# A change to a kernel

A Trainium2 kernel in raw Bass. Each change is traced through the code before it is run; then its result is given, and at the end why.

## The inputs

From the reference program:

~~~python
D_MODEL = 1024
BATCH = 1
SEQ = 256
DEPTH = 2
CHUNK = 64
N_MIXERS = 2
N_CONV_LAYERS = (DEPTH + 1) // 2
N_MLA_LAYERS = DEPTH // 2
D_FF = 2816
FFN_RES_WEIGHT = 0.5
CONV_WIDTH = 31
N_HEADS = 8
QK_NOPE = 128
QK_ROPE = 64
V_HEAD = 128
Q_LORA = 512
KV_LORA = 256
ROPE_THETA = 10000.0
Q_BLOCK = 128
RMS_EPS = 1e-6
POS_OFFSET_MAX = 65536
DEPTH_2 = 1
GRID_W = 64
CTX_LEN = 256
HG_HEADS = 4
HG_DK = 128
HG_DV = 128
HG_KEY = HG_HEADS * HG_DK
HG_VAL = HG_HEADS * HG_DV
HG_CHUNK = 64
ATT_HEADS = 8
ATT_KV_HEADS = 2
ATT_HEAD_DIM = 64
ATT_GROUPS = ATT_HEADS // ATT_KV_HEADS
ATT_Q = ATT_HEADS * ATT_HEAD_DIM
ATT_KV = ATT_KV_HEADS * ATT_HEAD_DIM
ROPE_AXIS_DIM = ATT_HEAD_DIM // 2
N_EXPERTS = 16
EC_CAPACITY_FACTOR = 2
EXPERT_FF = 1024
IN_SPLITS = (HG_KEY, HG_KEY, HG_KEY, HG_VAL, HG_VAL, ATT_Q, ATT_KV, ATT_KV, D_MODEL, D_MODEL)
IN_COLS = 3 * HG_KEY + 2 * HG_VAL + ATT_Q + 2 * ATT_KV + 2 * D_MODEL
N_MOD = 6
NORM_EPS = 1e-6
_drawn_inputs = setup_inputs
def setup_inputs(seed=0):
    out = dict(first_inputs(seed))
    for name, value in second_inputs(seed + 1).items():
        if name != "x":
            out[name + "_2"] = value
    return out
def setup_inputs(seed=0):
    import zlib
    import numpy as np
    out = dict(_drawn_inputs(seed))
    spreads = {}
    factors = {'ffn_norm1': 4.048,
     'mix_norm': 3.57,
     'ffn_norm2': 4.658,
     'conv_norm': 3.602,
     'mla_q_norm': 8.0,
     'mla_kv_norm': 8.0,
     'ctx_2': 4.542,
     'b_mod_2': 3.941,
     'norm2_g_2': 3.02,
     'hg_norm_g_2': 4.694,
     'q_norm_g_2': 8.0,
     'k_norm_g_2': 8.0}
    for name, (base, spread) in spreads.items():
        noise = np.random.default_rng([zlib.crc32(name.encode()), seed]).standard_normal(out[name].shape)
        drawn = base * np.exp(spread * noise) if base else spread * noise
        out[name] = __import__('jax').numpy.asarray(drawn.astype(out[name].dtype))
    for name, factor in factors.items():
        out[name] = (out[name] * factor).astype(out[name].dtype)
    return out
~~~

## The kernel

This version passes the check below. Parts that the changes do not touch are left out, as marked.

~~~python
from contextlib import ExitStack
import numpy as np
import concourse.bass as bass
from concourse import mybir
F32 = mybir.dt.float32
F32R = mybir.dt.float32r
I32 = mybir.dt.int32
U8 = mybir.dt.uint8
BF16 = mybir.dt.bfloat16
ALU = mybir.AluOpType
ACT = mybir.ActivationFunctionType
AX_X = mybir.AxisListType.X
# ... lines 13 to 15 left out
T = 256
TT = T // P
FF = 2816
# ... lines 19 to 21 left out
FF_CHUNK = 256
FF_STEPS = FF // FF_CHUNK
# ... lines 24 to 26 left out
UKV_KEYS, UKV_VALUES, ROPE_BANK = 2, ((4, 0), (4, 7)), 5
# ... lines 28 to 35 left out
EXPERTS, CAP, EFF = 16, 32, 1024
# ... lines 37 to 39 left out
STREAM = [("ffn0", 33), ("pw1", 8), ("mod_conv", 4), ("pw2", 1), ("mod_more", 4), ("pw2_end", 3), ("mod_gap", 2),
# ... lines 41 to 43 left out
FIRST = {}
_at = 0
for _name, _n in STREAM:
    FIRST[_name] = _at
# ... lines 48 to 54 left out
SPLIT = ("ffn0", "pw1", "pw2", "pw2_end", "ffn1", "ffn2", "ffn3")
# ... lines 56 to 63 left out
X_PIECES = {"ffn0": 4, "pw1": 4, "pw2": 4, "ffn1": 4, "ffn2": 4, "mla": 4, "mla_q": 1, "mla_kv": 1, "ffn3": 4,
            "merged": 4}
X_BEFORE = {name: sum(list(X_PIECES.values())[:i]) for i, name in enumerate(X_PIECES)}
NORMS = ("ffn0", "conv_in", "conv_out", "context", "ffn1", "ffn2", "mla", "mla_q", "mla_kv", "ffn3", "tokens", "final1")
NORM = {name: i + 1 for i, name in enumerate(NORMS)}
SQ_PIECES = {name: 4 if name in ("conv_out", "tokens") else 0 if name == "final1" else 1 for name in NORMS}
SQ_ALL = sum(SQ_PIECES.values())
SQ_BEFORE = {name: sum(SQ_PIECES[m] for m in NORMS[:i]) for i, name in enumerate(NORMS)}
# ... lines 72 to 155 left out
def build(nc, x, positions, ffn_norm1, ffn1_w1, ffn1_w3, ffn1_w2, mix_norm, ffn_norm2, ffn2_w1, ffn2_w3, ffn2_w2,
# ... lines 157 to 168 left out
    with ExitStack() as ctx:
# ... lines 170 to 172 left out
        def sem(name):
            if name not in sems:
                sems[name] = ctx.enter_context(nc.semaphore(name))
            return sems[name]
        ps = ctx.enter_context(nc.psum_tensor("banks", [P, 8, 512], F32))
# ... lines 178 to 191 left out
        squares = sb("squares", [P, KD, 2 * T])
# ... lines 193 to 241 left out
        x_split = split_tensor("x_split", [P, 2, KD, T], ROWS_AT)
# ... lines 243 to 279 left out
        def tap_room(j):
            if j in (2, 3):
                room = arena[:, ARENA - 2048 + 1024 * (j - 2):ARENA - 2048 + 1024 * (j - 1)]
            elif j in (4, 5):
                return squares[:, 4 * (j - 4):4 * (j - 4) + 4, T:2 * T]
# ... lines 285 to 301 left out
        gated_r = nc.alloc_sbuf_tensor_at("gated_r", [P, KD, 256], F32R, offset=gated_at)
        tail_r = split_tensor("tail_r", [P, KD, 256], TAIL_AT)
        mla_x = split_tensor("mla_x", [P, 2, KD, T], 12 * T)
        lat_lo, lat_hi = split_tensor("lat_lo", [P, 6, T], 0), split_tensor("lat_hi", [P, 6, T], 33 * T)
        o_hi, o_lo = squares_r[:, :, 0:T], split_tensor("o_lo", [P, MLA_HEADS, T], 33 * T)
        def mla_room(name, j):
# ... lines 308 to 313 left out
            return gated_r[:, 0:4, :] if (name, j) == ("mla_a", 3) else gated_r[:, :, :]
# ... lines 315 to 343 left out
        x_hi = nc.alloc_sbuf_tensor_at("x_hi", [P, KD, 2 * T], F32R, offset=ring_at + 4 * (4 * SLOT + 16))
        x_rest = nc.alloc_sbuf_tensor_at("x_rest", [P, KD, 2 * T], F32R, offset=xn_at)
        w_rest = nc.alloc_sbuf_tensor_at("w_rest", [P, 4, KD, 256], F32R, offset=ring_at)
        w_gates = split_tensor("w_gates", [P, 2, SLOT], gates_at + 16)
        w_roots = nc.alloc_sbuf_tensor_at("w_roots", [P, KD, P], F32R, offset=roots_at)
# ... lines 349 to 354 stand in the diff
            if s == 19:
                return w_roots[:, :, :] if o == 0 else w_gates[:, 1, 1024:2048].rearrange("p (k c) -> p k c", k=KD)
            return w_hi(s)[:, :, o * P:o * P + P]
        def w_lo_half(s, o):
# ... lines 359 to 365 stand in the diff
        q_lvl = log_f.rearrange("p a t -> p (a t)").rearrange("p (r h t) -> p r h t", r=2, h=HG_HEADS)
        k_lvl = log_b.rearrange("p a t -> p (a t)").rearrange("p (r h t) -> p r h t", r=2, h=HG_HEADS)
# ... lines 368 to 414 left out
        GROUP = 4
# ... lines 416 to 429 left out
        squares_flat = squares[:, :, :].rearrange("p k t -> p (k t)")
# ... lines 431 to 458 left out
        x_banks = banks(0, 4).rearrange("p (k t) -> p k t", t=T)
# ... lines 460 to 477 left out
        PROJ = [("q", 0), ("q", 1), ("ff", 2), ("ff", 3), ("fb", 4), ("fb", 5), ("i", 6), ("i", 7), ("g", 8), ("g", 9),
                ("aq", 10), ("aq", 11), ("ak", 12), ("av", 12)] + [("ga", 13 + i) for i in range(4)] + \
# ... lines 480 to 482 left out
        LATER = 3
        EARLY = len(PROJ) - LATER
        LATER_BANK = (1, 6, 7)
        def proj_bank(step):
            if step >= EARLY:
                return LATER_BANK[step - EARLY]
            return 2 * (step % PAIRS) if step < EARLY - 1 else 5
# ... lines 490 to 492 left out
        def _(sp):
# ... lines 494 to 501 left out
            for half in range(2):
                c = slice(512 * half, 512 * half + 512)
# ... lines 504 to 525 left out
            def ffn(f):
                n0 = FIRST[f"ffn{f}"]
                w1, w3, w2 = w_ffn[f]
                def up(n, w, c, more):
                    wait_free(sp, n, more)
                    src = w.rearrange("(k p) (s c) -> s p k c", p=P, c=FF_CHUNK)[bass.ds(c, 1)]
                    sp.dma_start(slot(n).rearrange("p (k c) -> p k c", k=KD),
                                 src.rearrange("o p k c -> p (o k) c")).then_inc(slot_full[PLACE[n]], 16)
# ... lines 534 to 538 left out
                if f == 0:
                    for half, arrived in ((0, sem("first_half_in")), (1, slot_full[PLACE[n0]])):
                        c = slice(P * half, P * half + P)
                        sp.dma_start(slot(n0).rearrange("p (k c) -> p k c", k=KD)[:, :, c],
                                     w1.rearrange("(k p) c -> p k c", p=P)[:, :, c]).then_inc(arrived, 16)
                else:
                    up(n0, w1, 0, 0)
                up(n0 + 1, w3, 0, 0)
# ... lines 547 to 549 left out
                for c in range(first):
                    n = n0 + 2 + 3 * c
                    up(n, w1, c + 1, 0)
                    if n == SLOTS - 1:
                        small_inputs()
                    up(n + 1, w3, c + 1, 0)
                    down(n + 2, c, 0)
                with sp.Fori(0, (FF_STEPS - 1 - first) // 2) as i:
                    for j in range(first, first + 2):
                        n = n0 + 2 + 3 * j
                        up(n, w1, 2 * i + (1 + j), 6 * i)
                        up(n + 1, w3, 2 * i + (1 + j), 6 * i)
                        down(n + 2, 2 * i + j, 6 * i)
                down(n0 + 32, FF_STEPS - 1, 0)
# ... lines 564 to 632 left out
            sp.wait_ge(sem("hg_normed"), 1)
# ... lines 634 to 675 left out
        def _(pe):
            mm = pe.matmul
            def done(ins):
                ins.then_inc(slot_free, 1)
# ... lines 680 to 707 left out
            def sum_squares(m, k_tiles, n, bank, first=0, weights=None, at=0):
                per = k_tiles // SQ_PIECES[m]
                for i in range(k_tiles):
                    if i % per == 0:
                        pe.wait_ge(sem("squares_ready"), SQ_BEFORE[m] + i // per + 1)
                    w = ones[:, 0:P] if weights is None else weights[:, i:i + 1].to_broadcast([P, P])
                    last = mm(ps[:, bank, 0:n], w, squares[:, first + i, at:at + n],
# ... lines 715 to 720 left out
            def ffn(f):
                n0 = FIRST[f"ffn{f}"]
                steps = FF_STEPS * f
                def norm_sums():
                    pe.wait_ge(sem("squares_added"), f + 1 + f // 3)
                    if f == 3:
                        pe.wait_ge(sem("mod_copied"), MOD_SUM["last"])
                    for k in range(2):
                        last = mm(ps[:, 7, 0:T], ones[:, 0:P], squares[:, k, 0:T], start=(k == 0), stop=(k == 1))
                    last.then_inc(sem("sumsq_ready"), 1)
# ... lines 731 to 734 left out
                def up(n, bank, more, first=False, between=None):
                    for o in range(2):
                        if o == 1 and between is not None:
                            between()
                        wait_split(n, o, more)
                        for k in range(KD):
                            if first and o == 0 and k % 2 == 0:
                                if f > 0:
                                    clear(k // 2)
                                wait_x(f"ffn{f}", k // 2 + 1)
                            last = mm3(ps[:, bank, o * T:o * T + T], n, o, k, lambda part: x_split[:, part, k, :],
                                       start=(k == 0), stop=(k == KD - 1))
                        last.then_inc(half_done, 1)
# ... lines 748 to 757 left out
                        last.then_inc(half_done, 1)
                up(n0, 4, 0, first=True)
                if f == 0:
                    pe.wait_ge(sem("consts_in"), 16)
# ... lines 762 to 770 stand in the diff
                with pe.Fori(0, FF_STEPS // 2) as i:
                    for j in range(2):
                        n = n0 + 2 + 3 * j
                        b = 4 + (1 + j) % 2
                        up(n, b, 6 * i)
                        up(n + 1, b + 2, 6 * i)
                        down(n + 2, j, 6 * i, 2 * i)
                down(n0 + 32, FF_STEPS - 1, 0, 0, final=True)
            def split_product(n, bank, between=None):
                for o in range(2):
                    if o == 1 and between is not None:
                        between()
# ... lines 783 to 801 left out
            def added_sums(count, bank, at=0):
                pe.wait_ge(sem("conv_added"), count)
                for k in range(2):
                    last = mm(ps[:, bank, 0:T], ones[:, 0:P], squares[:, k, at:at + T], start=(k == 0), stop=(k == 1))
                last.then_inc(sem("sumsq_ready"), 1)
            def conv_sums(first, start=False, stop=False):
                for k in (first, first + 1):
                    last = mm(ps[:, 6, 0:T], ones[:, 0:P], squares[:, k, 0:T], start=(start and k == first),
                              stop=(stop and k == first + 1))
                return last
            def square_product(name, n_slots, src, bank0=0, k_tiles=KD, half_cols=256, halves=None):
                for j in range(n_slots):
# ... lines 814 to 816 left out
                    for o in range(per):
                        tile = j * per + o
                        for k in range(k_tiles):
                            if halves is not None and tile == 0 and k % 4 == 0:
                                pe.wait_ge(sem(halves), k // 4 + 1)
# ... lines 822 to 834 left out
            for j in range(KD):
# ... lines 836 to 840 left out
                else:
                    split_product(n, j % 4, between=(lambda: added_sums(1, 4)) if j == 1 else None)
            def mod_product(pair, cond, bank, first=True, last=True):
                for half in range(2):
                    n = MOD_PAIR[pair] + half
                    wait_full(pe, n)
                    for g in range(4):
                        ins = mm(ps[32 * g:32 * g + 32, bank, :], cond[:, 2 * (pair % 4) + half, :],
                                 slot(n)[:, 512 * g:512 * g + 512], start=(first and half == 0), stop=(last and half == 1))
                    done(ins)
# ... lines 851 to 884 left out
            pe.wait_ge(sem("squares_ready"), SQ_BEFORE["conv_out"] + 4)
            conv_sums(0)
            pe.wait_ge(sem("squares_ready"), SQ_BEFORE["conv_out"] + 5)
# ... lines 888 to 891 left out
            for j in range(4):
                if j == 0:
                    first_product(pw2_slot(j), 0, "pw2", [(0, 0), (1, 0), (0, 1), (1, 1), (2, 0), (2, 1), (3, 0), (3, 1)])
                else:
                    split_product(pw2_slot(j), j, between=(lambda: added_sums(3, 4, at=T)) if j == 1 else None)
# ... lines 897 to 906 left out
            def mla_norm_sums():
                pe.wait_ge(sem("squares_added"), 4)
                for k in range(2):
                    last = mm(ps[:, 4, 0:T], ones[:, 0:P], squares[:, k, 0:T], start=(k == 0), stop=(k == 1))
                last.then_inc(sem("sumsq_ready"), 1)
            mod_product(6, cond_late, 5, last=False)
            for j in range(3):
                hi, lo = mla_room("mla_a", j), mla_place("mla_a", j, ring_r)
                for o in range(2):
                    wait_part("mla_a", j, o)
                    c = slice(o * P, o * P + P)
# ... lines 918 to 1055 left out
            def hg_round(r):
# ... lines 1057 to 1062 left out
                        q = hg_q if r == ROUND_DIAG else q_lvl[:, r % 2]
                        last = mm(ps[:, 6 + s, hd * P:hd * P + P], k_lvl[:, r % 2, hd, s * P:s * P + P],
                                  q[:, hd, t * P:t * P + P], start=True, stop=True)
# ... lines 1066 to 1072 stand in the diff
                if PAIRS <= step < EARLY:
                    pe.wait_ge(sem("proj_taken"), step - PAIRS + 1)
                if step == 0:
# ... lines 1076 to 1087 left out
                if name == "i":
                    wait_rest(s, 1)
                    lo = w_rest[:, PLACE[n], :, :]
                    for t in range(4):
                        for k in range(KD):
                            tokens = slice(t * P, t * P + P)
                            for part, (x_, w_) in enumerate(((x_hi, w_hi(s)), (x_hi, lo), (x_rest, w_hi(s)))):
                                last = mm(ps[:, b + t // 2, (t % 2) * T:(t % 2) * T + T], x_[:, k, tokens], w_[:, k, :],
                                          start=(k == 0 and part == 0), stop=(k == KD - 1 and part == 2))
                    done(last)
                    return
# ... lines 1099 to 1105 stand in the diff
                    for k in range(KD):
                        if step == 1 and o == 0 and k == 4:
                            pe.wait_ge(sem("x_parts"), 4)
                        hi, lo = w_hi_half(s, o)[:, k, :], w_lo_half(s, o)[:, k, :]
                        mm(out_, hi, x_hi[:, k, rows], start=(k == 0), stop=False)
                        mm(out_, hi, x_rest[:, k, rows], start=False, stop=False)
# ... lines 1112 to 1118 stand in the diff
                if step == 1:
                    turn_mod(mod_rows_late[:, 1, :], "final", 7, 0)
                if step == 2:
                    pe.wait_ge(sem("squares_added"), 6)
                    for k in range(2):
                        last = mm(ps[:, 6, 0:T], ones[:, 0:P], squares[:, k, 0:T], start=(k == 0), stop=(k == 1))
# ... lines 1125 to 1131 left out
            pe.wait_ge(sem("proj_taken"), EARLY - 2)
# ... lines 1133 to 1141 left out
            pe.wait_ge(sem("proj_taken"), EARLY)
# ... lines 1143 to 1155 left out
            project(EARLY)
# ... lines 1157 to 1179 left out
            pe.wait_ge(sem("proj_taken"), EARLY + 1)
            for c in range(2):
                last = mm(ps[:, c, :], ones[:, 0:P], o_sq[:, 2 * c:2 * c + 2, :].rearrange("p a t -> p (a t)"),
                          start=True, stop=True)
            last.then_inc(sem("pe_mark"), 1)
# ... lines 1185 to 1191 stand in the diff
                if i >= 2:
                    pe.wait_ge(sem("att_exp"), 2 * (i - 1))
                for half in range(2):
                    rows = slice(64 * half, 64 * half + 64)
# ... lines 1196 to 1198 left out
            def att_turn(i):
                pe.wait_ge(sem("att_p"), i + 1)
                pe.wait_ge(sem("proj_taken"), EARLY + LATER)
# ... lines 1202 to 1207 left out
            def att_values(i):
                pair, t = i // TT, i % TT
                pe.wait_ge(sem("att_pt"), 2 * i + 2)
                v = slice((pair // 2) * ATT_HD, (pair // 2) * ATT_HD + ATT_HD)
                c = (pair % 2) * T + t * P
                for b in range(4):
                    for half in range(2):
                        last = mm(ps[64 * half:64 * half + 64, 4 + pair // 2, c:c + P], att_v[:, b, v],
# ... lines 1216 to 1225 stand in the diff
                    att_values(i - 3)
            pe.wait_ge(sem("att_exp"), 2 * PAIR_UNITS)
# ... lines 1228 to 1268 left out
            def row_sums(square, first=False, stop=False):
                for t in range(TT):
                    last = mm(ps[:, 5 + t, 0:1], square[:, t * P:t * P + P], ones[:, 0:1], start=first, stop=stop)
# ... lines 1272 to 1307 left out
            for a in range(2):
                pe.wait_ge(sem("squares_ready"), SQ_ALL + 4 + a)
# ... lines 1310 to 1367 left out
            def expert(e):
                group, own = e // GROUP, slice((e % GROUP) * CAP, (e % GROUP) * CAP + CAP)
# ... lines 1370 to 1390 left out
                for m in range(2):
                    for j in range(4):
                        if e == 0 and m == 0:
                            pe.wait_ge(sem("x_exp_taken"), j + 1)
                        product(m, j, lambda k: x_exp[:, k, own])
# ... lines 1396 to 1401 left out
                for k in range(4):
                    for half in range(2):
                        own = ident.rearrange("p (j half s) -> p half j s", half=2, s=CAP)[:, half, :, :]
                        last = mm(ps[64 * half:64 * half + 64, 7, 64 * k:64 * k + 64],
                                  hid_e.rearrange("p (c i) -> p i c", i=4)[:, k, :], own, start=True, stop=True)
# ... lines 1407 to 1415 left out
                for t in range(TT):
                    for half in range(2):
                        rows_ = slice(64 * half, 64 * half + 64)
# ... lines 1419 to 1430 left out
        def _(act):
            fn = act.activation
            act.wait_ge(sem("gains_ready"), 1)
            def square(src, first, n):
                k_tiles = src.shape[1]
                fn(squares[:, first:first + k_tiles, 0:n], src, ACT.Square).then_inc(sem("squares_ready"), 1)
            def square_pieces(before):
                fn(small[:, 28:29], eps_col[:, 0:1], ACT.Sqrt)
                for piece in range(4):
                    act.wait_ge(sem("h_updated"), before + piece + 1)
                    square(h[:, 2 * piece:2 * piece + 2, :], 2 * piece, T)
# ... lines 1442 to 1459 left out
            def start_products(n0, gain, updates, norm, bank):
                if n0 not in (FIRST["ffn0"], FIRST["ffn1"]):
# ... lines 1462 to 1464 left out
                elif n0 == FIRST["ffn2"]:
                    wait_done(act, FIRST["ffn1"] + 31)
                elif n0 - 1 in HALF:
                    wait_done(act, n0 - 2)
                for k in range(KD):
                    if n0 == FIRST["ffn0"]:
# ... lines 1471 to 1475 left out
                    elif k % 2 == 0:
                        act.wait_ge(sem("h_updated"), 4 * (updates - 1) + k // 2 + 1)
                    src = x_banks[:, k, :] if n0 == FIRST["ffn0"] else h[:, k, :]
                    ins = fn(x_split[:, 0, k, :], src, ACT.Copy, scale=gain[:, k:k + 1])
                    if k % 2 == 1:
                        ins.then_inc(sem("x_hi"), 1)
# ... lines 1482 to 1493 stand in the diff
                split_hi(n0 + 2, 0)
                root(norm, bank, D)
            def ffn(f, gain):
                n0 = FIRST[f"ffn{f}"]
                steps = FF_STEPS * f
# ... lines 1499 to 1515 left out
                with act.Fori(0, FF_STEPS // 2 - 1) as i:
                    chunk(0, i)
                    chunk(1, i)
                chunk(FF_STEPS - 3, 0)
                chunk(FF_STEPS - 2, 0, last=True)
                split_hi(n0 + 32, 1, columns=False)
                hidden_hi(FF_STEPS - 1, 0)
            def gains(name, layer):
                return vec_a[:, ROWS_A[name] + KD * layer:ROWS_A[name] + KD * layer + KD]
            def shift(m, c, half, row=0):
                for k in range(KD):
# ... lines 1527 to 1529 left out
                    ins = fn(o, o, ACT.Identity, bias=mod[:, row + k, c:c + 1])
                    if k % 2 == 1:
                        ins.then_inc(sem("modulated"), 1)
# ... lines 1533 to 1560 left out
            def square_pair(pair):
                if pair > 0:
                    act.wait_ge(sem("taps_copied"), pair)
                square(conv_acc[:, 2 * pair:2 * pair + 2, :], 2 * pair, T)
# ... lines 1565 to 1573 left out
            fn(squares[:, :, T:2 * T], ctx_rows, ACT.Square).then_inc(sem("squares_ready"), 1)
# ... lines 1575 to 1583 left out
                fn(x_g, x_g, ACT.Silu).then_inc(sem("x_hi"), 1)
# ... lines 1585 to 1609 left out
            for k in range(KD):
                if k % 2 == 0:
                    act.wait_ge(sem("h_updated"), 4 * 3 + k // 2 + 1)
                ins = fn(mla_x[:, 0, k, :], h[:, k, :], ACT.Copy, scale=gains("mix_norm", 1)[:, k:k + 1])
                if k % 2 == 1:
                    ins.then_inc(sem("x_hi"), 1)
            square(h[:, :, :], 0, T)
# ... lines 1617 to 1620 left out
            square(latent[:, 0:4, :], 0, T)
# ... lines 1622 to 1625 left out
            fn(lat_hi[:, 0:4, :], latent_n[:, 0:4, :], ACT.Copy).then_inc(sem("x_hi"), 1)
            act.wait_ge(sem("root_applied"), KD // 2 + 2)
            square(latent[:, 4:6, :], 4, T)
# ... lines 1629 to 1631 left out
            fn(lat_hi[:, 4:6, :], latent_n[:, 4:6, :], ACT.Copy).then_inc(sem("x_hi"), 1)
# ... lines 1633 to 1638 left out
            def take_keys(j):
                wait_done(act, FIRST["ukv"] + j)
                fn(k_nope[:, 4 * j:4 * j + 4, :].rearrange("p a t -> p (a t)"), banks(UKV_KEYS, 2), ACT.Copy)
                for t in range(TT):
                    ins = fn(v_tok[:, t, 4 * j:4 * j + 4, :].rearrange("p a v -> p (a v)"), ps[:, UKV_VALUES[j][t], :], ACT.Copy)
                ins.then_inc(sem("ukv_taken"), 1)
# ... lines 1645 to 1680 left out
            ffn(3, gains("ffn_norm2", 1))
            square_pieces(4 * 5)
# ... lines 1683 to 1689 stand in the diff
                    fn(w_hi_half(s, o), w_in_half(s, o), ACT.Copy).then_inc(sem("w_hi_ready"), 1)
            split_in(1)
# ... lines 1692 to 1698 left out
            split_in(2)
# ... lines 1700 to 1703 left out
            def taken(step):
                name, s = PROJ[step]
                b = proj_bank(step)
                if name == "ak":
# ... lines 1708 to 1714 left out
                elif name in ("ff", "fb"):
# ... lines 1716 to 1718 left out
                elif name == "i":
                    last = fn(hg_v[:, :, 256 * i:256 * i + 256].rearrange("p (b t) c -> p b t c", b=2),
                              two.rearrange("p b (t c) -> p b t c", c=256), ACT.Copy)
                elif name == "g":
                    last = fn(hg_gate[:, 2 * i:2 * i + 2, :].rearrange("p a t -> p (a t)"), one, ACT.Silu)
                elif name == "aq":
                    last = fn(att_q[:, 2 * i:2 * i + 2, :].rearrange("p a t -> p (a t)"), one, ACT.Copy)
                elif name == "ak":
# ... lines 1727 to 1729 left out
                elif name == "av":
                    last = fn(att_v.rearrange("p b c -> p (b c)"), one, ACT.Copy)
                else:
# ... lines 1733 to 1743 stand in the diff
                    dr, log = (0, log_f) if step == 3 else (1, log_b)
                    act.wait_ge(sem("proj_taken"), step + 1)
# ... lines 1746 to 1757 left out
                if step == 16:
                    act.wait_ge(sem("round_scores"), ROUNDS)
                    fn(att_sq[:, 0:4 * T], att_q.rearrange("p a t -> p (a t)"), ACT.Square)
                    fn(att_sq[:, 4 * T:8 * T], att_k.rearrange("p a t -> p (a t)"), ACT.Square
# ... lines 1762 to 1773 left out
            split_in(19)
            taken(EARLY)
            split_in(20)
            act.wait_ge(sem("pe_mark"), PE_MARK["hg_out"])
            fn(o_sq.rearrange("p a t -> p (a t)"), banks(2, 2), ACT.Square).then_inc(sem("hg_sq_ready"), 1)
# ... lines 1779 to 1782 left out
            fn(o_flat, banks(0, 2), ACT.Ln, bias=eps_col[:, 0:1], scale=1.0 / P).then_inc(sem("hg_log"), 1)
            act.wait_ge(sem("hg_log"), 1)
            fn(o_flat, o_flat, ACT.Exp, scale=-0.5).then_inc(sem("hg_rstd"), 1)
            taken(EARLY + 1)
# ... lines 1787 to 1801 left out
            for i in range(PAIR_UNITS + 2):
# ... lines 1803 to 1806 left out
                if i == 1:
                    taken(EARLY + 2)
# ... lines 1809 to 1813 left out
            def merged_round(piece):
                act.wait_ge(sem("merged_ready"), piece + 1)
                own = slice(2 * piece, 2 * piece + 2)
                fn(merged_hi[:, own, :], merged[:, own, :], ACT.Copy).then_inc(sem("x_hi"), 1)
# ... lines 1818 to 1821 left out
            act.wait_ge(sem("hg_normed"), 1)
# ... lines 1823 to 1831 left out
            for piece in range(3):
# ... lines 1833 to 1837 left out
                fn(h_sq if piece == 0 else h_sq_next, h[:, 2 * piece:2 * piece + 2, :], ACT.Square
                   ).then_inc(sem("squares_ready"), 1)
            act.wait_ge(sem("squares_added"), 8)
            for a in range(2):
                act.wait_ge(sem("h_updated"), 4 * 7 + a)
                fn(h_sq_next[:, a, :], h[:, KD - 2 + a, :], ACT.Square).then_inc(sem("squares_ready"), 1)
# ... lines 1844 to 1866 left out
            for j in range(4):
                act.wait_ge(sem("x_exp_product"), j + 1)
                for k in (2 * j, 2 * j + 1):
                    ins = modulated_rows(k, ps[:, 5 + j % 2, (k % 2) * P:(k % 2) * P + P])
                ins.then_inc(sem("x_exp_taken"), 1)
            spread_of(0)
            for e in range(EXPERTS):
# ... lines 1874 to 1879 left out
                if e % GROUP == GROUP - 1 and not final:
                    group = e // GROUP + 1
                    for k in range(KD):
                        if k % 4 == 0:
                            act.wait_ge(sem("x_exp_product"), 4 + 2 * (group - 1) + k // 4 + 1)
                        ins = modulated_rows(k, ps[:, 4 + k // 4, (k % 4) * P:(k % 4) * P + P])
                        if k % 4 == 3:
                            ins.then_inc(sem("x_exp_taken"), 1)
# ... lines 1888 to 1891 left out
            for t in range(TT):
                act.wait_ge(sem("moe_out"), t + 1)
                fn(xn_flat[:, t * D:t * D + D], banks(2 * t, 2), ACT.Square,
# ... lines 1895 to 1899 left out
        def _(dve):
            steps = [0]
            def step(ins):
                ins.then_inc(sem("dve_step"), 1)
# ... lines 1904 to 1930 left out
                dve.wait_ge(sem("x_hi"), X_BEFORE[name] + g + 1)
# ... lines 1932 to 1934 left out
            def add_squares(own):
                step(dve.tensor_tensor(own[:, 0:4], own[:, 0:4], own[:, 4:8], ALU.add))
                settle()
                dve.tensor_tensor(own[:, 0:2], own[:, 0:2], own[:, 2:4], ALU.add).then_inc(sem("conv_added"), 1)
            def split_lo(n, o, columns=True, more_halves=0):
                dve.wait_ge(sem("half_hi"), HALF[n] + o + 1 + more_halves)
                if o == 1 and n >= 1 and n - 1 not in HALF:
                    dve.wait_ge(slot_free, n)
                ins = dve.tensor_tensor(half_part(n, o, 1), half_slot(n, o, columns), half_part(n, o, 0).bitcast(F32),
                                        ALU.subtract)
                ins.then_inc(sem("half_split") if o == 0 else slot_free, 1)
            def split_lo_slot(n, columns=True):
                for o in range(2):
                    split_lo(n, o, columns)
            def gains(name, layer=0):
                return vec_a[:, ROWS_A[name] + KD * layer:ROWS_A[name] + KD * layer + KD]
            def update(factor, after, slots=None, f=None, los_last=False, rows=x_split):
                def lo(piece):
                    dve.wait_ge(sem("x_hi"), X_BEFORE[after[0]] + piece + 1)
                    for k in (2 * piece, 2 * piece + 1):
                        ins = dve.scalar_tensor_tensor(rows[:, 1, k, :], h[:, k, :], after[1][:, k:k + 1],
                                                       rows[:, 0, k, :].bitcast(F32), ALU.mult, ALU.subtract)
                    ins.then_inc(sem("x_split_ready"), 1)
                for piece in range(4):
                    if factor is not None:
                        if slots is not None:
                            wait_done(dve, slots(piece))
                        elif piece < 3:
# ... lines 1963 to 1981 left out
                dve.wait_ge(sem("mod_copied"), MOD_SUM[summed] - 1)
                dve.tensor_tensor(rows, ps[:, bank, :], rows, ALU.add).then_inc(sem("mod_copied"), 1)
# ... lines 1984 to 1995 stand in the diff
                split_lo(n0 + 2, 0)
                root(f"ffn{f}")
                scale = rstd[:, 0:T].unsqueeze(1).to_broadcast([P, 2, T])
# ... lines 1999 to 2004 left out
                def combine(n, c, more_halves, more):
                    wait_done(dve, n, more_halves)
                    scaled(c, hidden[:, c % 2, :, :], 6).then_inc(sem("up_scaled"), 1)
                    dve.wait_ge(sem("up_scaled"), done + c + 1 + more)
                    dve.wait_ge(sem("silu_ready"), done + c + 1 + more)
                    flat = hidden[:, c % 2, :, :].rearrange("p k t -> p (k t)")
                    dve.tensor_tensor(flat, silu_gate[:, c % 2, :], flat, ALU.mult).then_inc(sem("hidden_ready"), 1)
                    dve.wait_ge(sem("hid_hi"), done + c + 1 + more)
                    dve.tensor_tensor(hid_split[:, c % 2, 1, :, :], hidden[:, c % 2, :, :],
                                      hid_split[:, c % 2, 0, :, :].bitcast(F32), ALU.subtract
                                      ).then_inc(sem("hid_split_ready"), 1)
                def chunk(j, i, last=False):
                    n = n0 + 2 + 3 * j
                    split_lo(n, 1, True, 12 * i)
                    combine(n - 1 - (j > 0), j, 12 * i, 2 * i)
                    for s in (1, 2):
                        for o in range(2):
                            split_lo(n + s, o, s < 2, 12 * i)
                    split_lo(n + 3, 0, not last, 12 * i)
                    gate(n, 1 + j, 12 * i, 2 * i)
                gate(n0, 0, 0, 0)
                with dve.Fori(0, FF_STEPS // 2 - 1) as i:
                    chunk(0, i)
# ... lines 2028 to 2035 stand in the diff
                    split_lo(after_slot, 0)
                elif after_slot is not None:
                    split_lo_slot(after_slot)
                update(0.5, after, f=f, rows=rows)
                if after_slot == FIRST["ffn2"]:
                    split_lo(after_slot, 1)
            dve.wait_ge(sem("gains_ready"), 1)
            for piece in range(4):
                if piece == 2:
                    split_lo(FIRST["ffn0"], 0)
                dve.wait_ge(sem("x_hi"), X_BEFORE["ffn0"] + piece + 1)
                for k in (2 * piece, 2 * piece + 1):
                    ins = dve.scalar_tensor_tensor(x_split[:, 1, k, :], x_banks[:, k, :], gains("ffn_norm1", 0)[:, k:k + 1],
                                                   x_split[:, 0, k, :].bitcast(F32), ALU.mult, ALU.subtract)
                ins.then_inc(sem("x_split_ready"), 1)
            split_lo(FIRST["ffn0"], 1)
            for piece in range(4):
                dve.tensor_copy(h[:, 2 * piece:2 * piece + 2, :], x_banks[:, 2 * piece:2 * piece + 2, :]
                                ).then_inc(sem("h_loaded"), 1)
            ffn(0, after_slot=FIRST["pw1"], after=("pw1", gains("mix_norm", 0)))
            dve.wait_ge(sem("h_updated"), 4 * 1)
            split_lo(FIRST["pw1"] + 1, 0)
            dve.wait_ge(sem("squares_ready"), SQ_BEFORE["conv_in"] + 1)
            add_squares(squares[:, :, 0:T])
            split_lo(FIRST["pw1"] + 1, 1)
            split_lo(FIRST["pw1"] + 2, 0)
            root("conv_in")
            split_lo(FIRST["pw1"] + 2, 1)
# ... lines 2064 to 2100 left out
            def taps(*runs):
                for i in range(max(last - first for j, first, last in runs)):
                    for j, first, last in runs:
# ... lines 2104 to 2115 left out
                        ins = dve.scalar_tensor_tensor(acc, u, w_dw[:, j, w:w + 1], acc, ALU.mult, ALU.add)
                        if w < CONV_W - 1:
                            step(ins)
                            tap_done[j] = steps[0]
                        else:
                            ins.then_inc(sem("conv_done"), 1)
# ... lines 2122 to 2126 left out
            split_lo(FIRST["pw1"] + 5, 0)
            glu(1)
            split_lo(FIRST["pw1"] + 5, 1)
# ... lines 2130 to 2133 left out
            split_lo(FIRST["pw1"] + 7, 0)
            glu(2)
            split_lo(FIRST["pw1"] + 7, 1)
# ... lines 2137 to 2145 left out
            before = SQ_BEFORE["conv_out"]
            dve.wait_ge(sem("squares_ready"), before + 2)
            dve.tensor_tensor(squares[:, 2:4, 0:T], squares[:, 2:4, 0:T], squares[:, 4:6, 0:T], ALU.add
# ... lines 2149 to 2152 left out
            for g in range(4):
                for k in (2 * g, 2 * g + 1):
                    ins = dve.scalar_tensor_tensor(x_in[:, k, :], conv_acc[:, k, :], gains("conv_norm")[:, k:k + 1],
                                                   rstd[:, 0:T], ALU.mult, ALU.mult)
                ins.then_inc(sem("piece_normed"), 1)
# ... lines 2158 to 2161 left out
            add_squares(squares[:, :, T:2 * T])
            split_lo(pw2_slot(2), 0)
            root("context", T)
            split_lo(pw2_slot(2), 1)
# ... lines 2166 to 2199 left out
            split_lo(FIRST["ffn1"], 0)
            update(1.0, ("ffn1", gains("ffn_norm2", 0)), pw2_slot, los_last=True)
            split_lo(FIRST["ffn1"], 1)
# ... lines 2203 to 2208 left out
            dve.wait_ge(sem("squares_ready"), SQ_BEFORE["mla"] + 1)
            step(dve.tensor_tensor(squares[:, 0:4, 0:T], squares[:, 0:4, 0:T], squares[:, 4:8, 0:T], ALU.add))
            settle()
            dve.tensor_tensor(squares[:, 0:2, 0:T], squares[:, 0:2, 0:T], squares[:, 2:4, 0:T], ALU.add
# ... lines 2213 to 2221 left out
                dve.wait_ge(sem("x_hi"), X_BEFORE[name] + 1)
# ... lines 2223 to 2271 left out
            for half in range(2):
                rows = slice(64 * half, 64 * half + 64)
# ... lines 2274 to 2310 left out
            split_lo(FIRST["ffn3"], 0)
            update(1.0, ("ffn3", gains("ffn_norm2", 1)), lambda piece: FIRST["mla_o"] + piece)
            split_lo(FIRST["ffn3"], 1)
# ... lines 2314 to 2316 left out
            def rest_in(s):
                for o in range(2):
                    dve.wait_ge(sem("w_hi_ready"), MLA_ALL + 2 * s - 1 + o)
                    dve.tensor_tensor(w_lo_half(s, o), w_in_half(s, o), w_hi_half(s, o).bitcast(F32), ALU.subtract
                                      ).then_inc(sem("w_rest_ready"), 1)
# ... lines 2322 to 2325 left out
            rest_in(1)
            for g in range(4):
# ... lines 2328 to 2331 left out
                rest_x(g + 1, slice(2 * g, 2 * g + 2), slice(T, 2 * T))
            for g in range(2):
                rest_x(g + 5, slice(4 * g, 4 * g + 4), slice(0, T))
            rest_in(2)
            mod_add(11, mod_rows_late[:, 1, :], 5, "final")
            own = squares[:, :, 0:T]
            step(dve.tensor_tensor(own[:, 0:4], own[:, 0:4], own[:, 4:8], ALU.add))
            settle()
            dve.tensor_tensor(own[:, 0:2], own[:, 0:2], own[:, 2:4], ALU.add).then_inc(sem("squares_added"), 1)
            rest_in(3)
# ... lines 2342 to 2345 left out
            rest_in(4)
# ... lines 2347 to 2361 left out
            for dr, (key, log) in enumerate(((key_f, log_f), (key_b, log_b))):
                rest_in(5 + 2 * dr)
# ... lines 2364 to 2370 left out
                if dr == 0:
                    rest_in(6)
            settle()
            def halves(a, h_):
# ... lines 2375 to 2377 left out
            def decay_args(r_):
                h_ = half_of[r_]
                n = T // (2 * h_)
                for dr in range(2):
                    run = pre_x[:, dr, :, 1 - dr:1 - dr + T]
                    left, right = halves(run, h_)
                    d_left, d_right = halves(decay[:, r_ % 2, dr], h_)
# ... lines 2385 to 2389 left out
            def decayed(r_):
# ... lines 2391 to 2399 left out
                q_l, q_r = halves(q_out, h_)
                k_l, k_r = halves(k_out, h_)
                src_l, src_r = halves(hg_q, h_)
                kf_l, _ = halves(key_f[:, :, T:2 * T], h_)
                _, kb_r = halves(key_b[:, :, T:2 * T], h_)
                f_l, f_r = halves(decay[:, r_ % 2, 0], h_)
                b_l, b_r = halves(decay[:, r_ % 2, 1], h_)
# ... lines 2407 to 2425 left out
            for r_ in range(ROUNDS):
                if r_ in REST:
                    rest_in(REST[r_])
# ... lines 2429 to 2441 left out
            rest_in(16)
# ... lines 2443 to 2446 left out
            rest_in(17)
# ... lines 2448 to 2451 left out
            rest_in(18)
# ... lines 2453 to 2459 left out
            rest_in(19)
# ... lines 2461 to 2470 left out
            step(dve.tensor_tensor(sq[:, 0:4, :], banks(4, 2).rearrange("p (a t) -> p a t", t=T), sin_q, ALU.mult))
            step(dve.tensor_tensor(sq[:, 4:6, :], banks(7, 1).rearrange("p (a t) -> p a t", t=T), sin_k, ALU.mult))
# ... lines 2473 to 2478 stand in the diff
            r = ROWS_B["hg_norm_g_2"]
            for hd in range(HG_HEADS):
# ... lines 2481 to 2487 stand in the diff
                                  negate=True).then_inc(sem("att_max"), 1)
            def att_norm(i):
# ... lines 2490 to 2517 left out
            for piece in range(4):
# ... lines 2519 to 2522 left out
                own = slice(2 * piece, 2 * piece + 2)
                o, m = gate_b[:, own, :], merged[:, own, :]
# ... lines 2525 to 2530 left out
                dve.wait_ge(sem("x_hi"), X_BEFORE["merged"] + piece + 1)
                dve.tensor_tensor(merged_lo[:, own, :], m, merged_hi[:, own, :].bitcast(F32), ALU.subtract
                                  ).then_inc(sem("x_split_ready"), 1)
            for j in range(4):
# ... lines 2535 to 2543 left out
                if j in (1, 2):
                    dve.wait_ge(sem("squares_ready"), SQ_ALL + j + 1)
# ... lines 2546 to 2566 left out
            E16 = slice(0, EXPERTS)
# ... lines 2568 to 2584 left out
            def picked(group):
                iota = const("iota").unsqueeze(1).to_broadcast([P, GROUP, CAP])
                for t in range(TT):
                    own = slot_tok[:, t, GROUP * group:GROUP * group + GROUP].unsqueeze(2).to_broadcast([P, GROUP, CAP])
                    last = dve.tensor_tensor(picks[:, t, :].rearrange("p (e c) -> p e c", e=GROUP), iota, own, ALU.is_equal)
# ... lines 2590 to 2636 left out
~~~

## The check

Each version is built for the chip and then run in the instruction-level simulator with its race detector on. The run must end, and the outputs must be finite and agree with the reference within bounds. A version can fail by a data race, a semaphore race, a deadlock, NaN or inf, wrong values, a read of memory that it has not written, or a refusal by the build. The simulator fills memory that was never written with NaN and refuses most reads of bytes that still belong to an earlier tile.

## Change 1, to the kernel above

~~~diff
--- before.py
+++ after.py
@@ -349,6 +349,8 @@
         def w_hi(s):
             if s in (14, 16, 18, 20):
                 return x_hi[:, :, 0:T]
+            if s == 7:
+                return gated_r[:, :, :]
             own = 0 if s < 12 and s % 2 == 1 or s == 13 else 1
             return w_gates[:, own, :].rearrange("p (k c) -> p k c", k=KD)
         def w_hi_half(s, o):
@@ -359,7 +361,7 @@
             return w_rest[:, PLACE[w_in_slot(s)], :, o * P:o * P + P]
         def w_in_half(s, o):
             return slot(w_in_slot(s)).rearrange("p (k c) -> p k c", k=KD)[:, :, o * P:o * P + P]
-        HI_BEFORE = {14: 12, 15: 12, 16: 14, 17: 15, 18: 16, 19: 17, 20: 18}
+        HI_BEFORE = {7: 5, 9: 7, 14: 12, 15: 12, 16: 14, 17: 15, 18: 16, 19: 17, 20: 18}
         hg_gate = gated[:, 0, :].rearrange("p (a t) -> p a t", t=T)
         state0 = gated[:, 1, :].rearrange("p (d h v) -> p d h v", d=2, h=HG_HEADS)
         decay = squares[:, :, :].rearrange("p k t -> p (k t)").rearrange("p (r d h t) -> p r d h t", r=2, d=2, h=HG_HEADS)
@@ -762,9 +764,8 @@
                     pe.wait_ge(sem("h_loaded"), 4)
                     for b in range(4):
                         clear(b)
-                else:
-                    norm_sums()
-                up(n0 + 1, 6, 0, between=norm_sums if f == 0 else None)
+                norm_sums()
+                up(n0 + 1, 6, 0)
                 pe.wait_ge(sem("std_ready"), NORM[f"ffn{f}"])
                 if f in (1, 2):
                     pe.wait_ge(sem("mod_copied"), MOD_SUM["gap" if f == 1 else "mid"])
@@ -1066,7 +1067,7 @@
                 last.then_inc(sem("round_scores"), 1)
             def wait_rest(s, o):
                 pe.wait_ge(sem("w_rest_ready"), MLA_ALL + 2 * s - 1 + o)
-            def project(step):
+            def project(step, halves=(0, 1)):
                 name, s = PROJ[step]
                 n = w_in_slot(s)
                 b = proj_bank(step)
@@ -1099,7 +1100,7 @@
                 wide = name in ("ff", "fb", "ak", "av")
                 pe.wait_ge(sem("x_parts"), 6 if wide else 2 if step == 1 else 4)
                 rows = slice(0, 2 * T) if wide else slice(T, 2 * T)
-                for o in {"ak": (0,), "av": (1,)}.get(name, (0, 1)):
+                for o in {"ak": (0,), "av": (1,)}.get(name, halves):
                     if o == 1:
                         wait_rest(s, 1)
                     out_ = ps[:, b + (o if name in ("ff", "fb") else 0), :] if wide else ps[:, b, o * T:o * T + T]
@@ -1112,7 +1113,7 @@
                         last = mm(out_, lo, x_hi[:, k, rows], start=False, stop=(k == KD - 1))
                 if name == "ak":
                     last.then_inc(sem("pe_mark"), 1)
-                else:
+                elif 1 in halves:
                     done(last)
             for step in range(EARLY):
                 project(step)
@@ -1185,7 +1186,7 @@
             pe.wait_ge(sem("router_shift_ready"), 1)
             project(EARLY + 1)
             pe.wait_ge(sem("att_ready"), 1)
-            pe.wait_ge(sem("hg_normed"), 1)
+            pe.wait_ge(sem("hg_log"), 1)
             pe.wait_ge(sem("proj_taken"), EARLY + 2)
             def att_scores(i):
                 pair, t = i // TT, i % TT
@@ -1216,10 +1217,13 @@
                                   att_pt[:, i % 2, half, b, :], start=(b == 0), stop=(b == 3), skip_group_check=True)
                 last.then_inc(sem("att_out"), 1)
             for i in range(PAIR_UNITS + 3):
+                if i == 1:
+                    project(EARLY + 2, (0,))
+                    pe.wait_ge(sem("hg_normed"), 1)
                 if i < PAIR_UNITS:
                     att_scores(i)
                 if i == 1:
-                    project(EARLY + 2)
+                    project(EARLY + 2, (1,))
                 if 2 <= i < PAIR_UNITS + 2:
                     att_turn(i - 2)
                 if i >= 3:
@@ -1482,12 +1486,16 @@
                 if n0 == FIRST["ffn0"]:
                     wait_full(act, n0)
                     split_hi(n0, 1)
+                    for piece in range(4):
+                        act.wait_ge(sem("h_loaded"), piece + 1)
+                        own = slice(2 * piece, 2 * piece + 2)
+                        ins = fn(squares[:, own, 0:T], h[:, own, :], ACT.Square)
+                    ins.then_inc(sem("squares_ready"), 1)
                 split_hi(n0 + 1, 0)
-                if n0 == FIRST["ffn0"]:
-                    act.wait_ge(sem("h_loaded"), 4)
                 if n0 == FIRST["ffn3"]:
                     mod_copy(9, mod_rows_late[:, 1, :], 7)
-                square(h[:, :, :], 0, T)
+                if n0 != FIRST["ffn0"]:
+                    square(h[:, :, :], 0, T)
                 split_hi(n0 + 1, 1)
                 if n0 == FIRST["ffn1"]:
                     mod_copy(4, mod_rows_late[:, 0, :], 5)
@@ -1683,7 +1691,7 @@
             root("tokens", 4, D, eps=eps_sq)
             def split_in(s):
                 n = w_in_slot(s)
-                if s >= 3:
+                if s >= 3 and s != 7:
                     act.wait_ge(slot_free, w_in_slot(HI_BEFORE.get(s, s - 2)) + 1)
                 wait_full(act, n)
                 for o in range(2):
@@ -1733,11 +1741,11 @@
                     g, i = (gate_a, s - 13) if name == "ga" else (gate_b, s - 17)
                     last = fn(g[:, 2 * i:2 * i + 2, :].rearrange("p a t -> p (a t)"), one, ACT.Sigmoid)
                 last.then_inc(sem("proj_taken"), 1)
-            NEXT = {step: step + 2 for step in range(1, 12)} | {13: 14, 14: 15, 15: 16, 16: 17, 17: 18}
+            NEXT = {step: (step + 2,) for step in range(1, 12)} | {4: (6, 7), 5: ()} | {step: (step + 1,) for step in range(13, 18)}
             for step in range(EARLY):
                 taken(step)
-                if step in NEXT:
-                    split_in(NEXT[step])
+                for s in NEXT.get(step, ()):
+                    split_in(s)
                 if step == 2:
                     root("final1", 6, D, region=T)
                 if step in (3, 5):
@@ -1984,12 +1992,15 @@
             def ffn(f, after_slot=None, after=None, rows=x_split):
                 n0 = FIRST[f"ffn{f}"]
                 done = FF_STEPS * f
-                split_lo(n0 + 1, 0)
+                if f > 0:
+                    split_lo(n0 + 1, 0)
                 dve.wait_ge(sem("squares_ready"), SQ_BEFORE[f"ffn{f}"] + 1)
                 step(dve.tensor_tensor(squares[:, 0:4, 0:T], squares[:, 0:4, 0:T], squares[:, 4:8, 0:T], ALU.add))
                 settle()
                 dve.tensor_tensor(squares[:, 0:2, 0:T], squares[:, 0:2, 0:T], squares[:, 2:4, 0:T], ALU.add
                                   ).then_inc(sem("squares_added"), 1)
+                if f == 0:
+                    split_lo(n0 + 1, 0)
                 split_lo(n0 + 1, 1)
                 if f == 2:
                     mod_add(5, mod_rows_late[:, 0, :], 5, "mid")
@@ -2028,8 +2039,8 @@
                     chunk(1, i)
                 chunk(FF_STEPS - 3, 0)
                 chunk(FF_STEPS - 2, 0, last=True)
+                combine(n0 + 30, FF_STEPS - 1, 0, 0)
                 split_lo(n0 + 32, 1, columns=False)
-                combine(n0 + 30, FF_STEPS - 1, 0, 0)
                 if after_slot == FIRST["mla_a"]:
                     mla_weights("mla_a", 0)
                 elif after_slot == FIRST["ffn2"]:
@@ -2473,6 +2484,7 @@
             settle()
             dve.tensor_tensor(att_qr, rot[:, 0:4, :], sq[:, 0:4, :], ALU.add)
             dve.tensor_tensor(att_kr[:, :, T:2 * T], rot[:, 4:6, :], sq[:, 4:6, :], ALU.add).then_inc(sem("att_ready"), 1)
+            rest_in(20)
             dve.wait_ge(sem("hg_rstd"), 1)
             step(dve.tensor_tensor(o_sq, o_hg, hg_gate, ALU.mult))
             settle()
@@ -2481,7 +2493,6 @@
                 last = dve.scalar_tensor_tensor(o_hg[:, hd, :], ps[:, 2 + hd // 2, (hd % 2) * T:(hd % 2) * T + T],
                                                 vec_b[:, r + hd:r + hd + 1], o_sq[:, hd, :], ALU.mult, ALU.mult)
             last.then_inc(sem("hg_normed"), 1)
-            rest_in(20)
             def att_max(i):
                 dve.wait_ge(sem("att_scores"), i + 1)
                 dve.tensor_reduce(att_stat[:, 0, 2 * i:2 * i + 2], ps[:, 2 * (i % 2):2 * (i % 2) + 2, :], AX_X, ALU.max,
~~~

### Trace

1. Hunks.
- H1: `w_hi(7)` becomes `gated_r`, an F32R alias at `gated_at`.
- H2: `HI_BEFORE` gains `7: 5` and `9: 7`.
- H3: PE `ffn`: for f == 0 `norm_sums()` (bank 7, `squares_added`) runs before `up(n0 + 1, ...)`.
- H4 to H6: `project(step, halves)`; `done` only when 1 is in `halves`.
- H7: PE waits on `hg_log` in place of `hg_normed` before the attention loop.
- H8: at i == 1: half 0 of `project(EARLY + 2)` (bank 7), wait on `hg_normed`, scores, half 1.
- H9: ACT squares for ffn0 in four pieces, before `split_hi(n0 + 1, 0)`.
- H10, H11: `split_in(7)` skips its `slot_free` wait and follows `split_in(6)` after `taken(4)`.
- H12: DVE `split_lo(n0 + 1, 0)` for f == 0 goes after the `squares_added` increment.
- H13: `combine(n0 + 30, ...)` before `split_lo(n0 + 32, 1)`.
- H14, H15: `rest_in(20)` before the `hg_rstd` wait.

2. H3, H9, H12: a cycle in ffn0? PE waits `squares_added >= 1`. DVE increments it after `squares_ready >= SQ_BEFORE["ffn0"] + 1 = 1`. ACT's fourth piece increments once, matching `SQ_PIECES["ffn0"] = 1`. The pieces wait `h_loaded` 1 to 4, which DVE posts before it enters `ffn(0)`, after `split_lo(FIRST["ffn0"], 1)`. That needs `split_hi(n0, 1)`, issued by ACT ahead of the squares. The chain ends at slot n0's DMA, so no cycle. `half_hi` and `half_split` keep their order of increments.

3. Same hunks: is bank 7 free for the earlier `norm_sums`? `x_banks` is banks 0 to 3 and `up(n0, 4)` uses bank 4; `clear(b)` keeps its `h_loaded >= 4` wait. Piece p reads `h[:, 2p:2p+2]` after `h_loaded >= p + 1`, the copy of those rows. One increment on the last piece covers four writes: the Trainium skill, "PSUM — Partial Sum Buffer", states that the ScalarE queue is strict FIFO and that an attached update fires on completion. Closed.

4. H13: does `combine` need what `split_lo(n0 + 32, 1)` gives? `combine` waits `wait_done(n0 + 30)`, `silu_ready`, `hid_hi`. ACT runs `split_hi(n0 + 32, 1)` and then `hidden_hi(10)`. If `split_hi` waited on DVE's later `split_lo`, the old order would be needed; but `split_lo(n0 + 32, 1)` consumes that `split_hi` through `half_hi`, so the edge points the other way. Before the swap, `split_lo(n0 + 32, 0)` is already done inside `chunk(9, last=True)` as `split_lo(n + 3, 0)`, n = n0 + 29. The moved instruction increments `slot_free`; the count for slot n0 + 30 is taken earlier, since `chunk(9)` issues `split_lo(n0 + 30, 1)` and `split_lo(n0 + 31, 1)` ahead. `wait_done` itself is left out. No cycle on the printed lines.

5. H1, H10, H11: rooms for the high parts. Old rooms: s = 5, 7, 9 in `w_gates[:, 0]`, s = 6, 8 in `w_gates[:, 1]`. New: 7 in `gated_r`. `NEXT` gives 3:(5), 4:(6, 7), 5:(), 6:(8), 7:(9). The `w_hi_ready` order stays 5, 6, 7, 8, 9, so `MLA_ALL + 2 * s - 1 + o` in `rest_in` is unchanged. `split_in(9)` writes `w_gates[:, 0]`, last read by step 5; it waits for slot 7 done, which PE reaches after step 5. `split_in(7)` keeps `wait_full(act, n)`. That DMA needs an earlier ring slot freed by PE; step 5 needs `rest_in(5)`, fed by `split_in(5)` issued after `taken(3)`. `w_rest` has 4 places, so slot 7 follows slot 3, done before `taken(4)`. No cycle.

6. Who else uses `gated` around `split_in(7)`? Shape [P, KD, 256] matches `w_in_half`. Earlier readers include `mla_room`, on PE, before ffn3; ACT has since waited on later PE results. Later writers: `hg_gate = gated[:, 0, :]` is written in `taken(8)` and `taken(9)`, after PE finished step 8, hence after step 7's matmuls: the Trainium skill, "TensorE: Matmul & The Clock Gate", states that matmuls start and end in program order. `rest_in(7)` reads `gated_r` before step 7 can run. `state0 = gated[:, 1, :]` lies in the same 8 KiB if each row is 1024 floats. It is [2, 4, 128] and depends on the values of steps 6 and 7; its writer is left out. `x_hi_half` readers for s = 7 all go through `w_hi`, so step 7 reads what ACT wrote under the same name. Closed on the printed lines, with `state0` unseen.

7. H7: what did `hg_normed` protect? DVE reads banks 2 and 3 in `scalar_tensor_tensor(o_hg[:, hd, :], ps[:, 2 + hd // 2, ...])` and then increments `hg_normed`. ACT reads `banks(0, 2)` in the `Ln` that increments `hg_log`. `att_max` shows scores i in banks `2 * (i % 2)` and the next: i = 0 banks 0, 1; i = 1 banks 2, 3; i = 2 banks 0, 1. Scores 0 now waits `hg_log >= 1`, the last read of banks 0, 1. `project(EARLY + 1)` uses `LATER_BANK[1] = 6`, and `project(EARLY)` bank 1 was taken at `proj_taken >= EARLY + 1`. Scores 1 waits `hg_normed >= 1` inside the loop. ACT's `Square` of `banks(2, 2)` precedes the `Ln`. `hg_log` is incremented once and waited at 1 by two engines, with no ambiguity. Can DVE read banks 2, 3 while PE writes 0, 1 and 7? Different banks, which the same PSUM page reports as clean.

8. H8: half 0 of step EARLY + 2 (s = 20, name "gb", not wide) writes `ps[:, 7, 0:T]` before the `hg_normed` wait. Last printed reader of bank 7: DVE's `banks(7, 1)` product, followed by `settle()` and the `att_ready` increment, which PE has waited for. The two halves are separate groups; half 0 is complete before half 1's `start` clears the bits, and data stays. `done(last)` fires once, in the second call: `1 in (0,)` is false, `1 in (1,)` true. For "av" the default `halves` holds 1. The head of `project` runs twice; its printed lines are waits, idempotent; lines 1076 to 1087 are left out.

9. H14, H15: `rest_in(20)` waits `w_hi_ready` for s = 20. ACT issues `split_in(20)` before the `hg_out` square, so ahead of `hg_rstd`. It waits for slot 18 done, step EARLY, which PE runs before `att_ready`. DVE order 19, 20 is kept. It writes `w_rest[:, PLACE[n]]`, last read four slots earlier, ordered through the DMA's `wait_free`, `wait_full` and `w_hi_ready`. PE's half 0 needs `w_rest_ready`, which no longer depends on `hg_normed`; `hg_rstd` needs only PE's earlier bank 0, 1 sums. No cycle.

10. No step yields a fault. The riskiest new accesses are scores 0 into banks 0, 1, closed by `pe.wait_ge(sem("hg_log"), 1)`, and the unguarded write to `gated_r`, whose later overwrite by `hg_gate` is closed by `taken(8)` following step 7, with the `state0` writer unseen. The forecast is a pass.

Verdict before the run: it passes the check (chance of passing: 66 in 100).

### Result

The version passed the check. It also gave the right result on a Trainium2 chip.

## Why change 1 passed

A near version failed with a data race:

~~~text
PsumBankConflict: PSUM bank conflict (core 0): DVE READ(banks) and the earlier Activation READ(banks) both use PSUM bank 0, partitions 0-31, and nothing orders them: the earlier instruction is Activation instruction #11 and engine DVE is only synchronized with Activation instructions through #2.
Prior Instruction I-8536 : ACT Activation out=[dt.float32@squares_set:[[4096, 128], [512, 8], [1, 256]]] in=[dt.float32@banks_set:[[4096, 128], [1, 2048]], 0, 1, 0] func=ActivationFunctionType.Square  update:S[squares_ready]++1
[cut]
~~~

From that version to this one:

~~~diff
--- before.py
+++ after.py
@@ -763,5 +763,4 @@
                     pe.wait_ge(sem("consts_in"), 16)
                     pe.wait_ge(sem("h_loaded"), 4)
-                    pe.wait_ge(sem("squares_ready"), SQ_BEFORE["ffn0"] + 1)
                     for b in range(4):
                         clear(b)
@@ -1488,5 +1487,9 @@
                     wait_full(act, n0)
                     split_hi(n0, 1)
-                    square(x_banks, 0, T)
+                    for piece in range(4):
+                        act.wait_ge(sem("h_loaded"), piece + 1)
+                        own = slice(2 * piece, 2 * piece + 2)
+                        ins = fn(squares[:, own, 0:T], h[:, own, :], ACT.Square)
+                    ins.then_inc(sem("squares_ready"), 1)
                 split_hi(n0 + 1, 0)
                 if n0 == FIRST["ffn3"]:
~~~

The most fragile place is the earlier ffn0 square on ScalarE. Its values exist both in `x_banks` (PSUM banks 0 to 3) and in `h` (SBUF). This version squares `h[:, own, :]` after `act.wait_ge(sem("h_loaded"), piece + 1)`, so it reads finished rows and leaves the banks alone.

The near version had `square(x_banks, 0, T)`. That is I-8536, a Square reading 2048 floats, four banks. The message names a DVE read of bank 0, synchronized with Activation only through #2. It is likely the piece 0 `scalar_tensor_tensor` on `x_banks[:, k, :]`, which waits only for `x_hi` at 1.

The rule comes from the message, and the Trainium skill, "PSUM — Partial Sum Buffer", agrees: two engines on one bank and quadrant collide, reads against reads included. The near version on a chip is not run.

ScalarE's `ACT.Copy` reads of `x_banks` also stand in the passing kernel. Each pair of k fills one bank and increments `x_hi`, and DVE waits for that count before reading the bank.

The other risky edit holds through two waits. Scores 0 (banks 0, 1) follows `hg_log`, and scores 1 (banks 2, 3) follows `hg_normed`.

The trace in hindsight. Step 3 decided it: piece p reads `h` after `h_loaded >= p + 1`. It did not note that reading `h` keeps ScalarE off the banks DVE is reading, and step 10 ranked other accesses as riskiest.

Step 6 is false in one name: "`x_hi_half` readers"; the function is `w_hi_half`.

Resting on left-out lines: step 4 (`wait_done`), steps 5 and 9 (`PLACE`, four slots apart), step 6 (the wait in `taken`, the `state0` writer), step 8 (the head of `project` run twice, the name "gb").

The race-checked pass and the right chip result settle the `state0` and doubled-head doubts for these inputs.

To carry over. When an instruction is moved earlier, check whether its source is a PSUM bank that another engine reads in the same window; ScalarE and VectorE reads of one bank and quadrant need an order between them, such as a semaphore, or one can read an SBUF copy after the copy's own increment.
